# A change to a kernel

A Trainium2 kernel in Tile for eight cores. Each change is traced through the code before it is run; then its result is given, and at the end why.

## The inputs

From the reference program:

~~~python
D_MODEL = 1024
BATCH = 1
SEQ = 1024
DEPTH = 1
MIX_WIDTH = D_MODEL
GLA_WIDTH = MIX_WIDTH // 2
POOL_WIDTH = MIX_WIDTH - GLA_WIDTH
GLA_HEADS = 4
GLA_DV = GLA_WIDTH // GLA_HEADS
GLA_DK = GLA_DV // 2
GLA_KEY_WIDTH = GLA_HEADS * GLA_DK
GLA_GATE_RANK = 16
GLA_TAU = 16.0
GLA_CHUNK = 64
POOL_WINDOWS = (2, 4, 8, 16)
POOL_GROUPS = len(POOL_WINDOWS)
POOL_GROUP_WIDTH = POOL_WIDTH // POOL_GROUPS
PEER_HEADS = 8
PEER_NKEYS = 128
PEER_EXPERTS = PEER_NKEYS * PEER_NKEYS
PEER_QDIM = 256
PEER_HALF = PEER_QDIM // 2
PEER_TOPK = 16
PEER_TOKEN_BLOCK = 128
N_MOD = 6
EPS = 1e-6
IN_SIZES = (GLA_KEY_WIDTH, GLA_KEY_WIDTH, GLA_WIDTH, GLA_WIDTH, GLA_GATE_RANK, GLA_GATE_RANK, POOL_WIDTH)
IN_COLS = sum(IN_SIZES)
IN_SPLITS = tuple(int(s) for s in np.cumsum(IN_SIZES)[:-1])
kernel_name = "hybrid_gla_pool_peer_encoder_layer"
_drawn_inputs = setup_float32
def setup_float32(seed: int = 0) -> dict:
    key = jax.random.key(0)
    ks = jax.random.split(key, 24)
    L, D = DEPTH, D_MODEL
    f32 = jnp.float32
    def nrm(k, shape, scale):
        return jax.random.normal(k, shape, f32) * scale
    def gain(k, shape):
        return 1.0 + 0.01 * jax.random.normal(k, shape, f32)
    return {
        "x": jax.random.normal(ks[0], (BATCH, SEQ, D), f32),
        "c": jax.random.normal(ks[1], (BATCH, D), f32),
        "w_mod": nrm(ks[2], (L, D, N_MOD * D), 0.5 * D ** -0.5),
        "b_mod": nrm(ks[3], (L, N_MOD * D), 0.01),
        "g_pre_mix": gain(ks[4], (L, D)),
        "g_post_mix": gain(ks[5], (L, D)),
        "w_in": nrm(ks[6], (L, D, IN_COLS), D ** -0.5),
        "w_alpha_f": nrm(ks[7], (L, GLA_GATE_RANK, GLA_KEY_WIDTH), GLA_GATE_RANK ** -0.5),
        "b_alpha_f": nrm(ks[8], (L, GLA_KEY_WIDTH), 0.01),
        "w_alpha_b": nrm(ks[9], (L, GLA_GATE_RANK, GLA_KEY_WIDTH), GLA_GATE_RANK ** -0.5),
        "b_alpha_b": nrm(ks[10], (L, GLA_KEY_WIDTH), 0.01),
        "g_gla_head": gain(ks[11], (L, GLA_WIDTH)),
        "w_pool": nrm(ks[12], (L, POOL_GROUPS, POOL_GROUP_WIDTH, POOL_GROUP_WIDTH), POOL_GROUP_WIDTH ** -0.5),
        "pool_scale": gain(ks[13], (L, POOL_WIDTH)),
        "w_out": nrm(ks[14], (L, MIX_WIDTH, D), MIX_WIDTH ** -0.5),
        "g_pre_ffn": gain(ks[15], (L, D)),
        "g_post_ffn": gain(ks[16], (L, D)),
        "w_peer_q": nrm(ks[17], (L, D, PEER_HEADS * PEER_QDIM), D ** -0.5),
        "peer_sub_keys": nrm(ks[18], (L, PEER_HEADS, 2, PEER_NKEYS, PEER_HALF), PEER_HALF ** -0.5),
        "peer_u": nrm(ks[19], (L, PEER_EXPERTS, D), D ** -0.5),
        "peer_v": nrm(ks[20], (L, PEER_EXPERTS, D), PEER_HEADS ** -0.5),
    }
def setup_float32(seed=0):
    import zlib
    import numpy as np
    out = dict(_drawn_inputs(seed))
    spreads = {}
    factors = {'g_pre_mix': 2.835,
     'g_post_mix': 3.119,
     'b_alpha_f': 7.443,
     'b_alpha_b': 6.528,
     'g_gla_head': 4.303,
     'pool_scale': 3.539,
     'g_post_ffn': 8.0}
    for name, (base, spread) in spreads.items():
        noise = np.random.default_rng([zlib.crc32(name.encode()), seed]).standard_normal(out[name].shape)
        drawn = base * np.exp(spread * noise) if base else spread * noise
        out[name] = jnp.asarray(drawn.astype(out[name].dtype))
    for name, factor in factors.items():
        out[name] = (out[name] * factor).astype(out[name].dtype)
    return out
def setup_inputs():
    return {k: jnp.asarray(v).astype(jnp.bfloat16) for k, v in setup_float32(0).items()}
~~~

## The kernel

This version passes the check below. Parts that the changes do not touch are left out, as marked.

~~~python
import numpy as np
import concourse.bass as bass
from concourse import mybir
from concourse.kernels.custom_comms.mesh import (
    tile_mesh_allgather_device,
    tile_mesh_alltoall_device,
    tile_mesh_reducescatter_device,
)
A = mybir.AluOpType
AF = mybir.ActivationFunctionType
X = mybir.AxisListType.X
BF = mybir.dt.bfloat16
F32 = mybir.dt.float32
I32 = mybir.dt.int32
RG = [list(range(8))]
EPS = 1e-6
AXES = ("core_a", "core_b", "hbm")
DEBUG = False
def input_shard_spec():
    return {
        "c": (None, AXES),
        "w_mod": (None, AXES, None),
        "peer_u": (None, AXES, None),
        "peer_v": (None, AXES, None),
    }
def _bands():
    S = 1024
    out = np.zeros((4, 128, 5, 128), np.float32)
    for g, w in enumerate((2, 4, 8, 16)):
        full = np.zeros((S, S), np.float64)
        for t in range(S):
            lo, hi = max(t - w // 2, 0), min(t + w // 2, S)
            full[lo:hi, t] += 1.0 / (hi - lo)
            full[t, t] -= 1.0
        blk = lambda a, b: full[a * 128:(a + 1) * 128, b * 128:(b + 1) * 128]
        out[g, :, 0] = blk(0, 0)
        out[g, :, 1] = blk(3, 3)
        out[g, :, 2] = blk(7, 7)
        out[g, :, 3] = blk(2, 3)
        out[g, :, 4] = blk(4, 3)
    return out
def _gla_consts():
    j = np.arange(128)[:, None]
    i = np.arange(128)[None, :]
    same = (j // 64) == (i // 64)
    mf = 0.125 * (same & (j <= i)).astype(np.float32)
    mb = 0.125 * (same & (j > i)).astype(np.float32)
    cm = np.ones((128, 1024), np.float32)
    cm[:, ::64] = 0.0
    return np.concatenate([mf, mb, cm], axis=1)
def kernel(tc, ins, outs):
    nc = tc.nc
    V, S_, T, P, SY = nc.vector, nc.scalar, nc.tensor, nc.gpsimd, nc.sync
    out = outs[0]
    ENG = {mybir.EngineType.PE, mybir.EngineType.DVE, mybir.EngineType.Activation}
    streams = [0]
    def nxt():
        streams[0] += 1
        return ("s", streams[0] % 3)
    def dbg(name, ap):
        if DEBUG:
            d = nc.dram_tensor("dbg_" + name, list(ap.shape), ap.dtype)
            nc.gpsimd.dma_start(out=d[:], in_=ap)
# ... lines 64 to 68 left out
    with tc.sbuf_pool(name="base", bufs=1) as bp, \
            tc.tile_pool(name="dram", bufs=1, space=bass.MemoryType.DRAM) as dp:
        gdr = dp.tile([16, 128], F32, name="gdr")
        zbr = dp.tile([192, 1], F32, name="zbr")
        scr = dp.tile([1, 1], F32, name="scr")
        ident = bp.tile([128, 128], F32, name="ident")
        identb = bp.tile([128, 128], BF, name="identb")
        onesf = bp.tile([128, 128], F32, name="onesf")
        UT = bp.tile([128, 8, 16, 128], BF, name="UT")
        vcol = bp.tile([128, 88], F32, name="vcol")
        mv = bp.tile([128, 48], F32, name="mv")
        xo = bp.tile([128, 1024], BF, name="xo")
        gs2 = bp.tile([128, 8], F32, name="gs2")
        gc = bp.tile([128, 16], F32, name="gc")
        h2hi = bp.tile([128, 8, 128], BF, name="h2hi")
        rcvG = bp.tile([128, 8, 66], F32, name="rcvG")
        rcvP = bp.tile([128, 8, 64], F32, name="rcvP")
        iot = bp.tile([128, 128], I32, name="iot")
        x1 = bp.tile([128, 1024], F32, name="x1")
        G2 = bp.tile([128, 1024], F32, name="G2")
        G1 = bp.tile([128, 1024], F32, name="G1")
        v16 = bp.tile([128, 16, 16], F32, name="v16")
        h2a = bp.tile([128, 8, 1024], BF, name="h2a", tag="h2a")
        nh = bp.tile([128, 8], F32, name="nh")
        V.memset(nh[:], -0.5)
        epst = bp.tile([128, 1], F32, name="epst")
        V.memset(epst[:], EPS)
        V.memset(onesf[:], 1.0)
        P.affine_select(out=ident[:], in_=onesf[:], pattern=[[-1, 128]], compare_op=A.is_equal,
                        fill=0.0, base=0, channel_multiplier=1)
# ... lines 99 to 103 left out
        pz = pz_cm.__enter__()
        pa_cm = tc.sbuf_pool(name="p1a", bufs=1, side="right")
        pa = pa_cm.__enter__()
        man = tc.manual_schedule(engines=ENG)
        man.__enter__()
        payG = pz.tile([128, 8, 66], F32, name="payG")
        V.memset(payG[:, :, 64:66], 0.0)
        cT = pa.tile([128, 1], BF, name="cT")
        wm1 = pa.tile([128, 2048], BF, name="wm1")
        vra = pa.tile([56, 128], BF, name="vra")
        vrb = pz.tile([32, 128], BF, name="vrb")
        xn = [pa.tile([128, 2, 1024], BF, name=f"xn{i}") for i in range(4)]
        Wc = pz.tile([128, 8, 352], BF, name="Wc")
        wm2 = pz.tile([128, 4096], BF, name="wm2", tag="wm2")
        wAb = pz.tile([32, 128], BF, name="wAb")
        bab = pz.tile([128, 1], BF, name="bab")
        band = pz.tile([128, 5, 128], F32, name="band")
        glac = pz.tile([128, 1280], F32, name="glac")
        win = ins["w_in"][0].rearrange("(k p) n -> p k n", p=128)
        V.memset(wAb[:], 0.0)
        def vload(dst, names):
            r0 = 0
            for nm in names:
                n = ins[nm].shape[1] // 128
                SY.dma_start(out=dst[r0:r0 + n, :], in_=ins[nm][0, :].rearrange("(k p) -> k p", p=128))
                r0 += n
# ... lines 130 to 132 left out
        SY.dma_start(out=xn[0][:], in_=xv[:, 0])
        SY.dma_start(out=Wc[:, :, 320:352], in_=win[:, :, 1536:1568])
        vload(vra, ("g_pre_mix", "b_mod"))
        SY.dma_start(out=wAb[0:16, 0:64], in_=ins["w_alpha_f"][0][:, bass.ds(hd * 64, 64)])
        SY.dma_start(out=wAb[16:32, 64:128], in_=ins["w_alpha_b"][0][:, bass.ds(hd * 64, 64)])
        c32 = pz.tile([128, 1], F32, name="c32")
        cth = pz.tile([128, 1], F32, name="cth")
        chl = pz.tile([128, 2], BF, name="chl")
# ... lines 141 to 143 left out
        V.tensor_copy(chl[:, 0:1], c32[:])
        V.tensor_tensor(chl[:, 1:2], c32[:], chl[:, 0:1], A.subtract)
        modp = pz.tile([128, 48], F32, name="modp")
        mg1 = pz.tile([128, 8, 16], F32, name="mg1")
        mg2 = bp.tile([128, 8, 32], F32, name="mg2")
        def mod_part(wmt, o, n, dst):
            mps = ps1.tile([128, 512], F32, name="mps", tag="zn", bufs=2)
            for j in range(n):
                T.matmul(mps[:, 2 * j:2 * j + 2], wmt[:, j * 128:(j + 1) * 128], chl[:], start=True, stop=True)
            V.tensor_reduce(modp[:, o:o + n], mps[:, 0:2 * n].rearrange("p (j t) -> p j t", t=2), X, A.add)
            tile_mesh_allgather_device(tc, dst[:], modp[:, o:o + n], "R p f -> S p R f", replica_groups=RG, stream=nxt())
        def mod_sum(src, o, n):
            V.tensor_reduce(mv[:, o:o + n], src[:].rearrange("p R f -> p f R"), X, A.add)
            V.tensor_tensor(mv[:, o:o + n], mv[:, o:o + n], vcol[:, 8 + o:8 + o + n], A.add)
        mod_part(wm1, 0, 16, mg1)
        SY.dma_start(out=scr[:], in_=modp[0:1, 0:1])
        xT = pz.tile([128, 8, 1024], BF, name="xT", tag="xT")
        ssx = pz.tile([128, 8], F32, name="ssx")
        junk = pz.tile([128, 1024], BF, name="junk", tag="jk")
        def x_tile(i, evac=True):
            tp = ps1.tile([128, 1024], BF, name="tp", tag="tp", bufs=2)
            xi = xn[i // 2][:, i % 2, :]
            for k in range(8):
                T.transpose(tp[:, k * 128:(k + 1) * 128], xi[:, k * 128:(k + 1) * 128], identb[:])
            if evac:
                V.tensor_copy(xT[:, :, i * 128:(i + 1) * 128], tp[:].rearrange("p (k t) -> p k t", k=8))
            S_.activation(junk[:], xi, AF.Square, accum_out=ssx[:, i:i + 1])
            return tp
        SY.dma_start(out=xn[1][:], in_=xv[:, 1])
        SY.dma_start(out=xn[2][:], in_=xv[:, 2])
        SY.dma_start(out=xn[3][:], in_=xv[:, 3])
        SY.dma_start(out=Wc[:, :, 0:64], in_=win[:, :, bass.ds(hd * 64, 64)])
        SY.dma_start(out=Wc[:, :, 64:128], in_=win[:, :, bass.ds(hd * 64 + 256, 64)])
        SY.dma_start(out=Wc[:, :, 128:192], in_=win[:, :, bass.ds(pid * 64 + 512, 64)])
        SY.dma_start(out=Wc[:, :, 192:256], in_=win[:, :, bass.ds(pid * 64 + 1024, 64)])
        SY.dma_start(out=Wc[:, :, 256:320], in_=win[:, :, bass.ds(pid * 64 + 1568, 64)])
        SY.dma_start(out=bab[0:64, :], in_=ins["b_alpha_f"][0, bass.ds(hd * 64, 64)].unsqueeze(1))
        SY.dma_start(out=bab[64:128, :], in_=ins["b_alpha_b"][0, bass.ds(hd * 64, 64)].unsqueeze(1))
        SY.dma_start(out=glac[:], in_=glac_d[:, :])
        vload(vrb, ("g_post_mix", "g_pre_ffn", "g_post_ffn", "g_gla_head", "pool_scale"))
        SY.dma_start(out=wm2[:], in_=ins["w_mod"][0][:, 2048:6144])
        SY.dma_start(out=band[:], in_=bands_d[bass.ds(hd, 1), :, :, :].rearrange("o p a b -> (o p) a b"))
        SY.dma_start(out=xo[:], in_=ins["x"][0, bass.ds(pid * 128, 128), :])
        gsc = pz.tile([128, 8], F32, name="gsc")
        shl = pz.tile([128, 8, 2], BF, name="shl")
        Waf = pz.tile([128, 8, 32], F32, name="Waf", tag="g3")
        Wa = pz.tile([128, 8, 2, 32], BF, name="Wa")
        W2 = pz.tile([128, 8, 2, 320], BF, name="W2")
        wA4 = pz.tile([128, 128], BF, name="wA4")
        wA = pz.tile([32, 128], F32, name="wA")
        aHL = pz.tile([128, 1024], BF, name="aHL", tag="waT")
        rstdN = pz.tile([128, 8], F32, name="rstdN")
        rbc = pz.tile([128, 1024], F32, name="rbc")
        u = [ps1.tile([64, 512], F32, name=f"u{hf}", tag=f"A{hf}", bufs=1) for hf in range(2)]
        g = [None, None]
        def u_mm(hf):
            for k in range(8):
                T.matmul(u[hf][:], Wa[:, k].rearrange("p a b -> p (a b)"), xT[:, k, hf * 512:(hf + 1) * 512],
                         start=k == 0, stop=k == 7)
            sl = slice(hf * 512, (hf + 1) * 512)
            S_.activation(aHL[0:64, sl], u[hf][:], AF.Copy)
        def a_lo(hf):
            sl = slice(hf * 512, (hf + 1) * 512)
            V.tensor_tensor(aHL[64:128, sl], u[hf][:], aHL[0:64, sl], A.subtract)
        def g_mm(hf):
            g[hf] = ps1.tile([128, 512], F32, name="g", tag="tp", bufs=2)
            T.matmul(g[hf][:], wA4[:], aHL[:, hf * 512:(hf + 1) * 512], start=True, stop=True)
        def rstd_x(hf):
            c = slice(hf * 4, hf * 4 + 4)
            V.tensor_scalar(rstdN[:, c], ssx[:, c], 1.0 / 1024, EPS, A.mult, A.add)
            P.tensor_tensor(rstdN[:, c], rstdN[:, c], nh[:, c], A.pow)
        def rb_mm(hf):
            rb = ps1.tile([128, 512], F32, name="rb", tag="zn", bufs=2)
            for i in range(4):
                T.matmul(rb[:, i * 128:(i + 1) * 128], rstdN[:, hf * 4 + i:hf * 4 + i + 1].to_broadcast([128, 128]), ident[:],
                         start=True, stop=True)
            S_.activation(rbc[:, hf * 512:(hf + 1) * 512], rb[:], AF.Copy)
        x_tile(0)
        x_tile(1)
        vps = ps1.tile([128, 1024], BF, name="vps", tag="tp", bufs=2)
        T.transpose(vps[:, 0:56], vra[:], identb[0:56, 0:56])
        V.tensor_copy(vcol[:, 0:56], vps[:, 0:56])
        wps = ps1.tile([128, 512], F32, name="wps", tag="zn", bufs=2)
        for _ in range(8):
            T.matmul(wps[:], identb[:], xT[:, 0:4, 0:128], start=True, stop=True)
        for r in range(4):
            V.tensor_copy(wA4[32 * r:32 * r + 32, :], wAb[:])
        V.tensor_copy(wA[:], wAb[:])
        mod_sum(mg1, 0, 16)
        V.scalar_tensor_tensor(gsc[:], mv[:, 8:16], 1.0, vcol[:, 0:8], A.add, A.mult)
        V.tensor_tensor(Waf[:], Wc[:, :, 320:352], gsc[:].unsqueeze(2).to_broadcast([128, 8, 32]), A.mult)
        V.tensor_copy(Wa[:, :, 0, :], Waf[:])
        V.tensor_tensor(Wa[:, :, 1, :], Waf[:], Wa[:, :, 0, :], A.subtract)
        x_tile(2)
        x_tile(3)
        V.tensor_copy(shl[:, :, 0], mv[:, 0:8])
        V.tensor_tensor(shl[:, :, 1], mv[:, 0:8], shl[:, :, 0], A.subtract)
        rstd_x(0)
        u_mm(0)
        x_tile(4)
        x_tile(5)
        rb_mm(0)
        a_lo(0)
        x_tile(6)
        x_tile(7)
        rstd_x(1)
        for k in range(8):
            P.tensor_scalar(W2[:, k, 0, 0:128], Wc[:, k, 0:128], gsc[:, k:k + 1], None, A.mult)
        u_mm(1)
        g_mm(0)
        warm = pz.tile([128, 1], F32, name="warm")
        S_.activation(warm[:], nh[:, 0:1], AF.Softplus)
        zs_ = ps1.tile([128, 512], F32, name="zs_", tag="zn", bufs=2)
        for o, p, c0, c1 in ((0, 32, 320, 352), (2, 128, 0, 128), (4, 128, 128, 256), (6, 64, 256, 320)):
            for k in range(8):
                T.matmul(zs_[0:p, o:o + 2], Wc[:, k, c0:c1], shl[:, k, :], start=k == 0, stop=k == 7)
        za = pz.tile([32, 1], F32, name="za")
        zqd = pz.tile([128, 1], F32, name="zqd")
        zkd = pz.tile([128, 1], F32, name="zkd")
        zvd = pz.tile([128, 2], F32, name="zvd")
        ZB = pz.tile([128, 192], F32, name="ZB")
        a_lo(1)
        V.tensor_reduce(za[:], zs_[0:32, 0:2], X, A.add)
        for o in (0, 64):
            V.tensor_reduce(zqd[o:o + 64, :], zs_[0:64, 2:4], X, A.add)
# ... lines 269 to 271 left out
        SY.dma_start(out=zbr[0:128, :], in_=zvd[:, 0:1])
        SY.dma_start(out=zbr[128:192, :], in_=zvd[0:64, 1:2])
        SY.dma_start(out=ZB[:], in_=zbr[:, :].rearrange("a b -> b a").to_broadcast([128, 192]))
        for k in range(8):
            V.scalar_tensor_tensor(W2[:, k, 1, 0:128], Wc[:, k, 0:128], gsc[:, k:k + 1], W2[:, k, 0, 0:128], A.mult, A.subtract)
        g_mm(1)
        rb_mm(1)
        nba = pz.tile([128, 1], F32, name="nba")
        pa_cm.__exit__(None, None, None)
        pw_cm = tc.sbuf_pool(name="pw", bufs=1, side="right", reuse_waits="tile")
        pw = pw_cm.__enter__()
        wout = pw.tile([128, 8, 1024], BF, name="wout")
        wpool = pw.tile([128, 4, 128], BF, name="wpool")
        skT = pw.tile([128, 16, 128], BF, name="skT")
        sk = pw.tile([128, 16, 128], BF, name="sk")
        uv = ins["peer_u"][0].rearrange("(j p) d -> p j d", p=128)
        us = [pw.tile([128, 2, 1024], BF, name=f"us{n}") for n in range(4)]
        def u_load(j2):
            SY.dma_start(out=us[j2][:], in_=uv[:, 2 * j2:2 * j2 + 2, :])
# ... lines 291 to 299 left out
        def u_units(n, eng=None):
            for _ in range(n):
                if not units:
                    return
                j = units.pop(0)
                tp = ps1.tile([128, 1024], BF, name="tp", tag="tp", bufs=2)
                src = us[j // 2][:, j % 2, :] if j < 16 else sk[:, (j - 16) * 8:(j - 16) * 8 + 8, :].rearrange("p a b -> p (a b)")
                for k in range(8):
                    T.transpose(tp[:, k * 128:(k + 1) * 128], src[:, k * 128:(k + 1) * 128], identb[:])
                dst = UT[:, :, j, :] if j < 16 else skT[:, (j - 16) * 8:(j - 16) * 8 + 8, :]
                turn[0] += 1
                if eng == "A" or (eng is None and turn[0] % 2):
                    S_.activation(dst, tp[:].rearrange("p (k t) -> p k t", k=8), AF.Copy)
                else:
                    V.tensor_copy(dst, tp[:].rearrange("p (k t) -> p k t", k=8))
        zu = ps1.tile([128, 512], F32, name="zu", tag="zn", bufs=2)
        T.matmul(zu[:, 0:1], wA[:], za[:], start=True, stop=True)
        V.scalar_tensor_tensor(nba[:], zu[:, 0:1], -1.0, bab[:], A.mult, A.subtract)
        sp = pz.tile([128, 1024], F32, name="sp", tag="g1")
        Bc = pz.tile([128, 1024], F32, name="Bc", tag="Bc")
        eb = pz.tile([128, 1032], F32, name="eb", tag="g2")
        enb = pz.tile([128, 1024], F32, name="enb", tag="g3")
        for hf in range(2):
            sl = slice(hf * 512, (hf + 1) * 512)
            V.tensor_tensor(sp[:, sl], g[hf][:], rbc[:, sl], A.mult)
            S_.activation(sp[:, sl], sp[:, sl], AF.Softplus, scale=-1.0, bias=nba[:, 0:1])
        qk = ps1.tile([128, 1024], F32, name="qk", tag="B", bufs=1)
        def qk_mm(hf, hl, ks=range(8)):
            for k in ks:
                T.matmul(qk[:, hf * 512:(hf + 1) * 512], W2[:, k, hl, 0:128], xT[:, k, hf * 512:(hf + 1) * 512],
                         start=k + hl == 0, stop=k + hl == 8)
        qk_mm(0, 0)
        qk_mm(0, 1)
        for k in range(8):
            S_.activation(W2[:, k, 0, 128:320], Wc[:, k, 128:320], AF.Copy, scale=gsc[:, k:k + 1])
        for hf in range(2):
            sl = slice(hf * 512, (hf + 1) * 512)
            V.tensor_tensor_scan(Bc[0:64, sl], glac[0:64, 256:768], sp[0:64, sl], 0.0, A.mult, A.add)
            V.tensor_tensor_scan(Bc[64:128, sl][:, ::-1], glac[64:128, 256:768], sp[64:128, sl][:, ::-1], 0.0, A.mult, A.add)
        for k in range(8):
            V.scalar_tensor_tensor(W2[:, k, 1, 128:320], Wc[:, k, 128:320], gsc[:, k:k + 1], W2[:, k, 0, 128:320],
                                   A.mult, A.subtract)
        S_.activation(eb[:, 0:1024], Bc[:], AF.Exp, scale=-1.0 / 16)
        S_.activation(enb[:], Bc[:], AF.Exp, scale=1.0 / 16)
        mod_part(wm2, 16, 32, mg2)
        vpb = ps1.tile([128, 1024], BF, name="vpb", tag="tp", bufs=2)
        T.transpose(vpb[:, 0:32], vrb[:], identb[0:32, 0:32])
        qk_mm(1, 0)
        qk_mm(1, 1)
        zN = pz.tile([128, 8, 192], F32, name="zN")
        def z_tile(i):
            zn = ps1.tile([128, 512], F32, name="zn", tag="zn", bufs=2)
            for k in range(8):
                for hl in range(2):
                    T.matmul(zn[:, 0:192], xT[:, k, i * 128:(i + 1) * 128], W2[:, k, hl, 128:320],
                             start=k + hl == 0, stop=k + hl == 8)
            if i < 6:
                S_.activation(zN[:, i, :], zn[:, 0:192], AF.Copy, scale=rstdN[:, i:i + 1])
                P.tensor_tensor(zN[:, i, :], zN[:, i, :], ZB[:], A.add)
            else:
                V.scalar_tensor_tensor(zN[:, i, :], zn[:, 0:192], rstdN[:, i:i + 1], ZB[:], A.mult, A.add)
        q2 = pz.tile([128, 1024], F32, name="q2")
        k2 = pz.tile([128, 1024], F32, name="k2")
        gam = pz.tile([128, 16], F32, name="gam")
        gz = pz.tile([128, 16], F32, name="gz")
        for dst, o in ((k2, 64), (q2, 0)):
            for hf in range(2):
                sl = slice(hf * 512, (hf + 1) * 512)
                V.tensor_tensor(dst[o:o + 64, sl], qk[o:o + 64, sl], rbc[o:o + 64, sl], A.mult)
        z_tile(0)
        S_.activation(k2[0:64, :], k2[64:128, :], AF.Copy)
        z_tile(1)
        S_.activation(q2[64:128, :], q2[0:64, :], AF.Copy)
        z_tile(2)
        ebv = eb[:, 0:1024].rearrange("p (n c) -> p n c", c=64)
# ... lines 375 to 380 left out
        ke = pz.tile([128, 1024], F32, name="ke", tag="g1")
# ... lines 382 to 384 left out
        V.tensor_copy(vcol[:, 56:88], vpb[:, 0:32])
        mod_sum(mg2, 16, 32)
        V.tensor_tensor(gc[:, 0:8], mv[:, 16:24], vcol[:, 56:64], A.mult)
        V.tensor_tensor(gc[:, 8:16], mv[:, 40:48], vcol[:, 72:80], A.mult)
        V.scalar_tensor_tensor(gs2[:], mv[:, 32:40], 1.0, vcol[:, 64:72], A.add, A.mult)
        keN = pz.tile([128, 8, 128], F32, name="keN", tag="Bc")
        for hf in range(2):
            kp = ps1.tile([128, 512], F32, name="kp", tag="tp", bufs=2)
            for i in range(4):
                T.transpose(kp[:, i * 128:(i + 1) * 128], ke[:, (hf * 4 + i) * 128:(hf * 4 + i + 1) * 128], ident[:])
            S_.activation(keN[:, hf * 4:hf * 4 + 4, :].rearrange("p a b -> p (a b)"), kp[:], AF.Copy, scale=0.125)
        u_units(1, "A")
        z_tile(3)
        bandb = pz.tile([128, 2, 5, 128], BF, name="bandb", tag="Wu")
        pzb = pz.tile([128, 2, 8, 64], BF, name="pzb", tag="waT")
        P.tensor_copy(bandb[:, 0], band[:])
        P.tensor_tensor(bandb[:, 1], band[:], bandb[:, 0], A.subtract)
        z_tile(4)
        Ust = pz.tile([128, 1024], F32, name="Ust", tag="g3")
        U2 = ps1.tile([128, 2, 8, 64], F32, name="U2", tag="B", bufs=1)
        U2b = [ps1.tile([128, 2, 64], F32, name=f"U2b{e}", tag=f"A{e}", bufs=1) for e in range(2)]
        GS = pz.tile([128, 2, 8, 128], F32, name="GS", tag="wm2")
        sc, t2 = GS[:, 0], GS[:, 1]
        def scores(hf):
            sf = ps1.tile([128, 4, 128], F32, name="sf", tag="tp", bufs=2)
            sb = ps1.tile([128, 4, 128], F32, name="sb", tag="tp", bufs=2)
            for i in range(4):
                sl = slice((hf * 4 + i) * 128, (hf * 4 + i + 1) * 128)
                T.matmul(sf[:, i, :], k2[0:64, sl], q2[0:64, sl], start=True, stop=True)
                T.matmul(sb[:, i, :], k2[64:128, sl], q2[64:128, sl], start=True, stop=True)
            hs = slice(hf * 4, hf * 4 + 4)
            V.tensor_tensor(sc[:, hs, :], sf[:], glac[:, None, 0:128].to_broadcast([128, 4, 128]), A.mult)
            V.tensor_tensor(t2[:, hs, :], sb[:], glac[:, None, 128:256].to_broadcast([128, 4, 128]), A.mult)
        def u2_mm(i):
            for e in range(2):
                o = e * 64
                T.matmul(U2[:, e, i, :] if i < 6 else U2b[e][:, i - 6, :], keN[o:o + 64, i, :], zN[o:o + 64, i, 0:64], start=True, stop=True)
        scores(0)
        for i in range(4):
            u2_mm(i)
        gt = ps1.tile([128, 512], F32, name="gt", tag="tp", bufs=2)
        T.transpose(gt[0:16, 0:128], gc[:], ident[:])
        gct = pz.tile([16, 128], F32, name="gct", tag="jk")
        S_.activation(gct[:], gt[0:16, 0:128], AF.Copy)
        SY.dma_start(out=gdr[:], in_=gct[:])
        SY.dma_start(out=G1[:], in_=gdr[0:8, :].flatten().unsqueeze(0).to_broadcast([128, 1024]))
# ... lines 431 to 445 left out
        GB = pz.tile([128, 4, 1024], F32, name="GB", tag="xT")
        Sx = pz.tile([128, 1032], F32, name="Sx", tag="g2")
        th = GB[:, 2, 0:512].rearrange("p (a b) -> p a b", a=8)
        osq = GB[:, 2, 512:1024].rearrange("p (a b) -> p a b", a=8)
        gz3 = GB[:, 3, :].rearrange("p (v n) -> p v n", n=16)
        S_.activation(gz3, gz[:, None, :].to_broadcast([128, 64, 16]), AF.Copy)
        gzf = GB[:, 3, :]
        for e in range(2):
            V.tensor_copy(Us4[:, :, 6:8, e], U2b[e][:].rearrange("p i v -> p v i"))
        S_.activation(pzb[:, 0], zN[:, :, 128:192], AF.Copy)
        P.tensor_tensor(pzb[:, 1], zN[:, :, 128:192], pzb[:, 0], A.subtract)
        V.tensor_tensor_scan(Sx[0:64, 2:1026], gzf[0:64, :], Us[0:64, :], 0.0, A.mult, A.add)
        V.tensor_tensor_scan(Sx[64:128, 0:1024][:, ::-1], gzf[64:128, ::-1], Us[64:128, ::-1], 0.0, A.mult, A.add)
        O = ps1.tile([128, 8, 64], F32, name="O", tag="zn", bufs=2)
# ... lines 460 to 462 left out
        payP = pz.tile([128, 8, 64], F32, name="payP", tag="jk")
        pp = ps1.tile([128, 8, 64], F32, name="pp", tag="zn", bufs=2)
        first = [True]
        def band_mm(i, m, src, last=False):
            prods = ((0, 0), (0, 1), (1, 0)) if m in (0, 2) else ((0, 0), (0, 1))
            for n, (bh, zh) in enumerate(prods):
                T.matmul(pp[:, i, :], bandb[:, bh, m, :], pzb[:, zh, src, :], start=first[0],
                         stop=last and n == len(prods) - 1)
                first[0] = False
        for i in range(8):
            band_mm(i, 0 if i == 0 else (2 if i == 7 else 1), i)
            if i > 0:
                band_mm(i, 3, i - 1, last=i == 7)
            if i < 7:
                band_mm(i, 4, i + 1)
        S_.activation(payP[:], pp[:], AF.Copy)
        tile_mesh_alltoall_device(tc, rcvP[:], payP[:], replica_groups=RG, stream=nxt())
        S_.activation(th, zN[:, :, 64:128], AF.Tanh, scale=0.5)
        V.scalar_tensor_tensor(th, th, 1.0, zN[:, :, 64:128], A.add, A.mult)
        for i in range(8):
            for e in range(2):
                n = 2 * i + e
                rows = slice(64 if n == 0 else 0, 64 if n == 15 else 128)
                T.matmul(O[e * 64:e * 64 + 64, i, :], q2[rows, n * 64:n * 64 + 64],
                         Sx[rows, n + 1:n + 1 + 1024 - 15:16], start=False, stop=i == 7)
# ... lines 488 to 494 left out
        wq = p2.tile([128, 8, 2048], BF, name="wq")
        us += [p2.tile([128, 2, 1024], BF, name=f"us{n}") for n in range(4, 8)]
# ... lines 497 to 502 left out
        mh = p2.tile([128, 8, 128], BF, name="mh")
        ml = p2.tile([128, 8, 128], BF, name="ml")
        ph = p2.tile([128, 4, 128], BF, name="ph")
        pl = p2.tile([128, 4, 128], BF, name="pl")
        junk = p2.tile([128, 1024], BF, name="junk2")
        hp = p2.tile([128, 2, 512], F32, name="hp")
        def split(dst, src, scales):
            for f in range(4):
                if f < 2:
                    S_.activation(hp[:, dst, f * 128:(f + 1) * 128], src[0][:, f, :], AF.Copy,
                                  scale=vcol[:, scales + f:scales + f + 1])
                else:
                    V.tensor_scalar(hp[:, dst, f * 128:(f + 1) * 128], src[1][:, f - 2, :],
                                    vcol[:, scales + f:scales + f + 1], None, A.mult)
            d = mh[:, dst * 4:dst * 4 + 4, :].rearrange("p a b -> p (a b)")
            V.tensor_copy(d, hp[:, dst, :])
            V.tensor_tensor(ml[:, dst * 4:dst * 4 + 4, :].rearrange("p a b -> p (a b)"), hp[:, dst, :], d, A.subtract)
        tpl = ps1.tile([128, 4, 128], F32, name="tpl", tag="tp", bufs=2)
        for f in range(4):
            T.transpose(tpl[:, f, :], rcvP[:, 2 * f:2 * f + 2, :].rearrange("p a b -> p (a b)"), ident[:])
        S_.activation(ph[:], tpl[:], AF.Copy)
        V.tensor_tensor(pl[:], tpl[:], ph[:], A.subtract)
        yt = [ps1.tile([128, 2, 128], F32, name="yt", tag="zn", bufs=2) for _ in range(2)]
        for g in range(4):
            T.matmul(yt[g // 2][:, g % 2, :], wpool[:, g, :], ph[:, g, :], start=True, stop=False)
            T.matmul(yt[g // 2][:, g % 2, :], wpool[:, g, :], pl[:, g, :], start=False, stop=True)
        split(1, yt, 84)
        del yt
        u_units(1, "A")
        mx = [ps1.tile([128, 512], F32, name=f"mx{hf}", tag=f"A{hf}", bufs=1) for hf in range(2)]
        def mix(fs, hf, start, stop):
            for hl in range(2):
                for f in fs:
                    T.matmul(mx[hf][:], (mh, ml)[hl][:, f, :], wout[:, f, hf * 512:(hf + 1) * 512],
                             start=start and f == fs[0] and hl == 0, stop=stop and f == fs[-1] and hl == 1)
        mix((4, 5, 6, 7), 0, True, False)
        rsh = p2.tile([128, 4], F32, name="rsh")
        rv = rcvG[:].rearrange("p (h e) f -> p h e f", e=2)
        onN = p2.tile([128, 4, 2, 64], F32, name="onN")
# ... lines 542 to 545 left out
        ton = [ps1.tile([128, 2, 128], F32, name="ton", tag="zn", bufs=2) for _ in range(2)]
        for f in range(4):
            T.transpose(ton[f // 2][:, f % 2, :], onN[:, f, :, :].rearrange("p a b -> p (a b)"), ident[:])
        mix((4, 5, 6, 7), 1, True, False)
        split(0, ton, 80)
        del ton
        sm = p2.tile([128, 8], F32, name="sm")
        def rstd(dst, a):
            V.tensor_tensor(dst, sm[:, a:a + 1], sm[:, a + 1:a + 2], A.add)
            V.tensor_scalar(dst, dst, 1.0 / 1024, EPS, A.mult, A.add)
            P.tensor_tensor(dst, dst, nh[:, 0:1], A.pow)
        mg = p2.tile([128, 1024], F32, name="mg")
        for hf in range(2):
            sl = slice(hf * 512, (hf + 1) * 512)
            mix((0, 1, 2, 3), hf, False, True)
            S_.activation(junk[:, sl], mx[hf][:], AF.Square, accum_out=sm[:, hf:hf + 1])
            if hf:
                rstd(sm[:, 2:3], 0)
            V.tensor_tensor(mg[:, sl], mx[hf][:], G1[:, sl], A.mult)
        u_units(2, "A")
        for hf in range(2):
            sl = slice(hf * 512, (hf + 1) * 512)
            V.scalar_tensor_tensor(x1[:, sl], mg[:, sl], sm[:, 2:3], xo[:, sl], A.mult, A.add)
            S_.activation(junk[:, sl], x1[:, sl], AF.Square, accum_out=sm[:, 4 + hf:5 + hf])
        u_units(1, "V")
        rstd(sm[:, 6:7], 4)
        u_units(3, "A")
        h2n = p2.tile([128, 1024], F32, name="h2n")
        h2lo = p2.tile([128, 8, 128], BF, name="h2lo")
        h2f = p2.tile([128, 8, 128], F32, name="h2f")
        th2s = []
        for hf in range(2):
            V.tensor_scalar(h2n[:, hf * 512:(hf + 1) * 512], x1[:, hf * 512:(hf + 1) * 512], sm[:, 6:7], None, A.mult)
            th2 = ps1.tile([128, 4, 128], F32, name="th2", tag="zn", bufs=2)
# ... lines 580 to 582 left out
            for i in range(4):
                k = hf * 4 + i
                if hf == 0:
                    S_.activation(h2hi[:, k, :], th2[:, i, :], AF.Identity, scale=gs2[:, k:k + 1], bias=mv[:, 24 + k:25 + k])
                else:
                    V.tensor_scalar(h2hi[:, k, :], th2[:, i, :], gs2[:, k:k + 1], mv[:, 24 + k:25 + k], A.mult, A.add)
        tile_mesh_allgather_device(tc, h2a[:].rearrange("p k (R t) -> p k R t", R=8), h2hi[:],
                                   "R p k t -> S p k R t", replica_groups=RG, stream=nxt())
        for hf in range(2):
            for i in range(4):
                k = hf * 4 + i
                if hf == 0:
                    S_.activation(h2f[:, k, :], th2s[hf][:, i, :], AF.Identity, scale=gs2[:, k:k + 1], bias=mv[:, 24 + k:25 + k])
                else:
                    V.tensor_scalar(h2f[:, k, :], th2s[hf][:, i, :], gs2[:, k:k + 1], mv[:, 24 + k:25 + k], A.mult, A.add)
        del th2s, th2
        V.tensor_tensor(h2lo[:], h2f[:], h2hi[:], A.subtract)
        dbg("x1", x1[:]); dbg("h2hi", h2hi[:]); dbg("h2lo", h2lo[:])
        u_units(2, "A")
        sP = p2.tile([128, 16, 128], I32, name="sP")
        sF = sP[:].bitcast(F32)
        qhl = {}
        def s_mm(g):
            qh, ql = qhl[g]
            spn = ps1.tile([128, 4, 128], F32, name="spn", tag="tp", bufs=2)
            for m in range(4):
                T.matmul(spn[:, m, :], qh[:, m, :], skT[:, g * 4 + m, :], start=True, stop=False)
                T.matmul(spn[:, m, :], ql[:, m, :], skT[:, g * 4 + m, :], start=False, stop=True)
            V.scalar_tensor_tensor(sP[:, g * 4:g * 4 + 4, :], spn[:].bitcast(I32), -128,
                                   iot[:, None, :].to_broadcast([128, 4, 128]), A.bitwise_and, A.bitwise_or)
            for r in range(g * 4, g * 4 + 4):
                tmp = p2.tile([128, 128], F32, name="tmp", bufs=2)
# ... lines 615 to 617 left out
        for g in range(4):
            qp = ps1.tile([128, 4, 128], F32, name="qp", tag="zn", bufs=2)
            for m in range(4):
                for hl, k in [(0, k) for k in range(8)] + ([(1, k) for k in range(8)] if g else []):
                    T.matmul(qp[:, m, :], wq[:, k, (g * 4 + m) * 128:(g * 4 + m + 1) * 128],
                             (h2hi, h2lo)[hl][:, k, :], start=k + hl == 0 and (g > 0 or m == 0), stop=k + hl == 8)
# ... lines 624 to 631 left out
            qh = p2.tile([128, 4, 128], BF, name="qh", bufs=2)
            ql = p2.tile([128, 4, 128], BF, name="ql", bufs=2)
# ... lines 634 to 642 left out
        with tc.sbuf_pool(name="p3", bufs=1, reuse_waits="tile") as p3, tc.psum_pool(name="ps3", bufs=1, reuse_waits="tile") as ps3, \
                tc.sbuf_pool(name="pv", bufs=1, side="right", reuse_waits="tile") as pv, \
                tc.manual_schedule(engines=ENG | {mybir.EngineType.Pool}):
            Vt = pv.tile([128, 16, 1024], BF, name="Vt")
# ... lines 647 to 649 left out
            Ag = p3.tile([128, 8, 16, 128], BF, name="Ag")
            i1T = p3.tile([128, 128], BF, name="i1T")
            i2T = p3.tile([128, 128], BF, name="i2T")
            gT = p3.tile([128, 128], BF, name="gT")
            ablk = [(hf, j) for hf in range(2) for j in range(16)]
            def a_blocks(n):
                for _ in range(n):
                    if not ablk:
                        return
                    hf, j = ablk.pop(0)
                    pa_ = ps3.tile([128, 4, 128], F32, name="pa_", tag="pa", bufs=4)
                    for k in range(8):
                        T.matmul(pa_[:].rearrange("p a b -> p (a b)"), UT[:, k, j, :], h2a[:, k, hf * 512:(hf + 1) * 512],
                                 start=k == 0, stop=k == 7)
                    S_.activation(Ag[:, hf * 4:hf * 4 + 4, j, :], pa_[:], AF.Gelu)
            a_blocks(8)
            with tc.sbuf_pool(name="pt", bufs=1, reuse_waits="tile") as pt:
                ix = pt.tile([128, 16, 16], I32, name="ix")
                ixf = pt.tile([128, 8, 2, 16], F32, name="ixf")
# ... lines 669 to 672 left out
                cand = pt.tile([128, 8, 50], F32, name="cand")
                code = pt.tile([128, 8, 50], F32, name="code")
# ... lines 675 to 681 left out
                c8 = pt.tile([128, 8, 16], F32, name="c8")
                ct = pt.tile([128, 8, 50], F32, name="ct")
                def top16(dst, src):
                    for h in range(8):
                        V.max(dst[:, h, 0:8], src[:, h, :])
                        V.match_replace(ct[:, h, :], dst[:, h, 0:8], src[:, h, :], -3.0e38)
                        V.max(dst[:, h, 8:16], ct[:, h, :])
                pos = pt.tile([128, 50], F32, name="pos")
                posk = pt.tile([128, 50], F32, name="posk")
# ... lines 691 to 693 left out
                ex = pt.tile([128, 8, 50], F32, name="ex")
                c1 = pt.tile([128, 8, 1], F32, name="c1")
# ... lines 696 to 700 left out
                msk = pt.tile([128, 8, 50], F32, name="msk")
# ... lines 702 to 705 left out
                kx = pt.tile([128, 8, 16], F32, name="kx")
                kg = pt.tile([128, 8, 16], F32, name="kg")
                top16(kx, code[:])
                top16(kg, ex[:])
                ki = pt.tile([128, 8, 16], I32, name="ki")
                kj = pt.tile([128, 3, 128], I32, name="kj")
# ... lines 712 to 716 left out
                i12 = pt.tile([128, 3, 128], BF, name="i12")
                V.tensor_copy(i12[:, 0:2, :], kj[:, 0:2, :])
                pf = pt.tile([128, 8, 16], F32, name="pf")
                V.tensor_copy(pf[:].rearrange("p a b -> p (a b)"), kj[:, 2, :])
                V.tensor_tensor(kg[:], kg[:], pf[:], A.subtract)
                zs = pt.tile([128, 8], F32, name="zs")
# ... lines 723 to 726 left out
                ep = ps3.tile([128, 1024], BF, name="ep", tag="pg", bufs=2)
# ... lines 728 to 734 left out
            NP, CH = 4, 16
            with tc.sbuf_pool(name="pe", bufs=1, reuse_waits="tile") as pe:
                Gr = [pe.tile([128, 8, 16, 32], BF, name=f"Gr{n}") for n in range(NP)]
                def c_mul(pn, hf, jh):
                    sel = (slice(None), slice(hf * 4, hf * 4 + 4), slice(jh * 8, jh * 8 + 8))
                    a = Ag[sel + (slice(pn * 32, pn * 32 + 32),)]
                    V.tensor_tensor(a, a, Gr[pn][sel], A.mult)
                with tc.sbuf_pool(name="pg", bufs=1, reuse_waits="tile") as pg:
                    io3 = pg.tile([128, 128, CH], BF, name="io3")
                    P.iota(io3[:], pattern=[[1, 128], [0, CH]], base=0, channel_multiplier=0,
                           allow_small_or_imprecise_dtypes=True)
                    for pn in range(NP):
# ... lines 747 to 749 left out
                        Gs = pg.tile([128, 8, 16, 32], BF, name="Gs", bufs=2)
                        for q in range(32 // CH):
                            t0 = pn * 32 + q * CH
                            bsh = [128, 128, CH]
                            E1 = pg.tile(bsh, BF, name="E1", bufs=2)
                            E2 = pg.tile(bsh, BF, name="E2", bufs=2)
# ... lines 756 to 758 left out
                            for b in range(CH // 4):
# ... lines 760 to 763 left out
                                gq = ps3.tile([128, 4, 128], F32, name="gq", tag="pg", bufs=2)
# ... lines 765 to 779 left out
                with tc.sbuf_pool(name="py", bufs=1, reuse_waits="tile") as py:
                    ob = py.tile([128, 1024], BF, name="ob")
                    sm2 = py.tile([128, 4], F32, name="sm2")
                    jk = py.tile([128, 1024], BF, name="jk")
                    ov = out[0].rearrange("(r p) d -> p r d", p=128)
                    YT = [py.tile([128, 2048], BF, name=f"YT{n}") for n in range(2)]
                    r4s = [py.tile([128, 4, 256], F32, name=f"r4{n}") for n in range(2)]
                    rbs = [py.tile([128, 256], BF, name=f"rb{n}") for n in range(2)]
                    yg = py.tile([128, 1024], F32, name="yg")
                    x1t = py.tile([64, 256], F32, name="x1t")
                    G2t = py.tile([64, 256], F32, name="G2t")
                    ygt = py.tile([64, 256], F32, name="ygt")
                    obt = py.tile([64, 256], BF, name="obt")
                    blk = py.tile([64, 64], F32, name="blk")
# ... lines 794 to 797 left out
                    CHK = ((0, 64), (64, 32), (96, 16), (112, 16))
                    G0 = Gr[0][:].rearrange("p s j t -> p (s j t)")
                    G1_ = Gr[1][:].rearrange("p s j t -> p (s j t)")
                    PIECE = {(0, 0): (0, 4, G0[:, 0:2048]), (0, 1): (4, 4, G0[:, 2048:4096]),
# ... lines 802 to 805 left out
                    def b_piece(c, q, after=None, then=None):
                        t0, n = CHK[c]
                        d0, nd, r = PIECE[c, q]
                        Y = YT[turnY[0] % 2][:, 0:8 * nd * n].rearrange("p (s a t) -> p s a t", s=8, t=n)
                        Yt = YT[turnY[0] % 2][:, 0:8 * nd * n].rearrange("p (s t a) -> p s t a", s=8, t=n)
                        turnY[0] += 1
                        for a in range(nd):
                            dt = d0 + a if c < 3 else 2 * a + q
                            yp = ps3.tile([128, 512], F32, name="yp", tag="pa", bufs=4)
# ... lines 815 to 823 left out
                    def tree(c, q):
                        d0, nd, r = PIECE[c, q]
                        w = nd * CHK[c][1]
                        r4, rb = r4s[q % 2], rbs[q % 2]
                        f = r.rearrange("p (s f) -> p s f", s=8)
                        V.tensor_tensor(r4[:, :, 0:w], f[:, 0:4], f[:, 4:8], A.add)
                        V.tensor_tensor(r4[:, 0:2, 0:w], r4[:, 0:2, 0:w], r4[:, 2:4, 0:w], A.add)
                        V.tensor_tensor(rb[:, 0:w], r4[:, 0, 0:w], r4[:, 1, 0:w], A.add)
# ... lines 832 to 847 left out
                    def finish(c):
                        t0, n = CHK[c]
                        ts = slice(t0, t0 + n)
                        for dq in range(2):
                            sl = slice(dq * 512, (dq + 1) * 512)
                            S_.activation(jk[ts, sl], y2[dq][ts], AF.Square, accum_out=sm2[ts, dq:dq + 1])
                            V.tensor_tensor(yg[ts, sl], y2[dq][ts], G2[ts, sl], A.mult)
                        V.tensor_tensor(sm2[ts, 2:3], sm2[ts, 0:1], sm2[ts, 1:2], A.add)
                        S_.activation(sm2[ts, 3:4], sm2[ts, 2:3], AF.Sqrt, scale=1.0 / 1024, bias=epst[ts, 0:1])
                        V.reciprocal(sm2[ts, 3:4], sm2[ts, 3:4])
                        V.scalar_tensor_tensor(ob[ts], yg[ts], sm2[ts, 3:4], x1[ts], A.mult, A.add)
                    def send(c):
                        t0, n = CHK[c]
                        ts = slice(t0, t0 + n)
                        oa = bp.tile([128, 8, 1024], BF, name="oa", tag="h2a")
                        tile_mesh_allgather_device(tc, oa[ts], ob[ts], "R p f -> S p R f", replica_groups=RG, stream=nxt())
                        SY.dma_start(out=ov[ts], in_=oa[ts])
                    y2 = [ps3.tile([128, 512], F32, name=f"y2{dq}", tag=f"y2{dq}", bufs=1) for dq in range(2)]
# ... lines 866 to 877 left out
                    y3 = ps3.tile([128, 256], F32, name="y3", tag="pg", bufs=2)
                    sq = ps3.tile([64, 1], F32, name="sq", tag="pg", bufs=2)
# ... lines 880 to 888 left out
                    ot = py.tile([64, 8, 256], BF, name="ot")
# ... lines 890 to 897 left out
~~~

## The check

Each version is built for the chip and then run in the instruction-level simulator with its race detector on. The run must end, and the outputs must be finite and agree with the reference within bounds. A version can fail by a data race, a semaphore race, a deadlock, NaN or inf, wrong values, a read of memory that it has not written, or a refusal by the build. The simulator fills memory that was never written with NaN and refuses most reads of bytes that still belong to an earlier tile. Tile gives a tile its slot at its first write; tiles of one tag take their slots in the order in which the code first writes them, while other ready work may be reordered; a deadlock over slots is found when the kernel is built.

## Change 1, to the kernel above

~~~diff
--- before.py
+++ after.py
@@ -104,7 +104,7 @@
         pz = pz_cm.__enter__()
         pa_cm = tc.sbuf_pool(name="p1a", bufs=1, side="right")
         pa = pa_cm.__enter__()
-        man = tc.manual_schedule(engines=ENG)
+        man = tc.manual_schedule(engines=ENG | {mybir.EngineType.Pool})
         man.__enter__()
         payG = pz.tile([128, 8, 66], F32, name="payG")
         V.memset(payG[:, :, 64:66], 0.0)
@@ -160,15 +160,15 @@
         xT = pz.tile([128, 8, 1024], BF, name="xT", tag="xT")
         ssx = pz.tile([128, 8], F32, name="ssx")
         junk = pz.tile([128, 1024], BF, name="junk", tag="jk")
-        def x_tile(i, evac=True):
+        def x_tile(i, before=None):
             tp = ps1.tile([128, 1024], BF, name="tp", tag="tp", bufs=2)
             xi = xn[i // 2][:, i % 2, :]
             for k in range(8):
                 T.transpose(tp[:, k * 128:(k + 1) * 128], xi[:, k * 128:(k + 1) * 128], identb[:])
-            if evac:
-                V.tensor_copy(xT[:, :, i * 128:(i + 1) * 128], tp[:].rearrange("p (k t) -> p k t", k=8))
             S_.activation(junk[:], xi, AF.Square, accum_out=ssx[:, i:i + 1])
-            return tp
+            if before:
+                before()
+            V.tensor_copy(xT[:, :, i * 128:(i + 1) * 128], tp[:].rearrange("p (k t) -> p k t", k=8))
         SY.dma_start(out=xn[1][:], in_=xv[:, 1])
         SY.dma_start(out=xn[2][:], in_=xv[:, 2])
         SY.dma_start(out=xn[3][:], in_=xv[:, 3])
@@ -200,8 +200,8 @@
             for k in range(8):
                 T.matmul(u[hf][:], Wa[:, k].rearrange("p a b -> p (a b)"), xT[:, k, hf * 512:(hf + 1) * 512],
                          start=k == 0, stop=k == 7)
-            sl = slice(hf * 512, (hf + 1) * 512)
-            S_.activation(aHL[0:64, sl], u[hf][:], AF.Copy)
+        def a_hi(hf):
+            S_.activation(aHL[0:64, hf * 512:(hf + 1) * 512], u[hf][:], AF.Copy)
         def a_lo(hf):
             sl = slice(hf * 512, (hf + 1) * 512)
             V.tensor_tensor(aHL[64:128, sl], u[hf][:], aHL[0:64, sl], A.subtract)
@@ -224,7 +224,7 @@
         T.transpose(vps[:, 0:56], vra[:], identb[0:56, 0:56])
         V.tensor_copy(vcol[:, 0:56], vps[:, 0:56])
         wps = ps1.tile([128, 512], F32, name="wps", tag="zn", bufs=2)
-        for _ in range(8):
+        for _ in range(5):
             T.matmul(wps[:], identb[:], xT[:, 0:4, 0:128], start=True, stop=True)
         for r in range(4):
             V.tensor_copy(wA4[32 * r:32 * r + 32, :], wAb[:])
@@ -235,21 +235,27 @@
         V.tensor_copy(Wa[:, :, 0, :], Waf[:])
         V.tensor_tensor(Wa[:, :, 1, :], Waf[:], Wa[:, :, 0, :], A.subtract)
         x_tile(2)
-        x_tile(3)
+        x_tile(3, before=lambda: rstd_x(0))
         V.tensor_copy(shl[:, :, 0], mv[:, 0:8])
         V.tensor_tensor(shl[:, :, 1], mv[:, 0:8], shl[:, :, 0], A.subtract)
-        rstd_x(0)
-        u_mm(0)
         x_tile(4)
         x_tile(5)
+        u_mm(0)
+        x_tile(6)
+        x_tile(7, before=lambda: rstd_x(1))
+        a_hi(0)
+        a_lo(0)
         rb_mm(0)
-        a_lo(0)
-        x_tile(6)
-        x_tile(7)
-        rstd_x(1)
+        u_mm(1)
         for k in range(8):
-            P.tensor_scalar(W2[:, k, 0, 0:128], Wc[:, k, 0:128], gsc[:, k:k + 1], None, A.mult)
-        u_mm(1)
+            if k < 4:
+                P.tensor_scalar(W2[:, k, 0, 0:128], Wc[:, k, 0:128], gsc[:, k:k + 1], None, A.mult)
+            else:
+                S_.activation(W2[:, k, 0, 0:128], Wc[:, k, 0:128], AF.Copy, scale=gsc[:, k:k + 1])
+            V.scalar_tensor_tensor(W2[:, k, 1, 0:128], Wc[:, k, 0:128], gsc[:, k:k + 1], W2[:, k, 0, 0:128], A.mult, A.subtract)
+        a_hi(1)
+        a_lo(1)
+        rb_mm(1)
         g_mm(0)
         warm = pz.tile([128, 1], F32, name="warm")
         S_.activation(warm[:], nh[:, 0:1], AF.Softplus)
@@ -262,7 +268,6 @@
         zkd = pz.tile([128, 1], F32, name="zkd")
         zvd = pz.tile([128, 2], F32, name="zvd")
         ZB = pz.tile([128, 192], F32, name="ZB")
-        a_lo(1)
         V.tensor_reduce(za[:], zs_[0:32, 0:2], X, A.add)
         for o in (0, 64):
             V.tensor_reduce(zqd[o:o + 64, :], zs_[0:64, 2:4], X, A.add)
@@ -272,10 +277,7 @@
         SY.dma_start(out=zbr[0:128, :], in_=zvd[:, 0:1])
         SY.dma_start(out=zbr[128:192, :], in_=zvd[0:64, 1:2])
         SY.dma_start(out=ZB[:], in_=zbr[:, :].rearrange("a b -> b a").to_broadcast([128, 192]))
-        for k in range(8):
-            V.scalar_tensor_tensor(W2[:, k, 1, 0:128], Wc[:, k, 0:128], gsc[:, k:k + 1], W2[:, k, 0, 0:128], A.mult, A.subtract)
         g_mm(1)
-        rb_mm(1)
         nba = pz.tile([128, 1], F32, name="nba")
         pa_cm.__exit__(None, None, None)
         pw_cm = tc.sbuf_pool(name="pw", bufs=1, side="right", reuse_waits="tile")
@@ -336,12 +338,13 @@
             sl = slice(hf * 512, (hf + 1) * 512)
             V.tensor_tensor_scan(Bc[0:64, sl], glac[0:64, 256:768], sp[0:64, sl], 0.0, A.mult, A.add)
             V.tensor_tensor_scan(Bc[64:128, sl][:, ::-1], glac[64:128, 256:768], sp[64:128, sl][:, ::-1], 0.0, A.mult, A.add)
+            if hf == 0:
+                mod_part(wm2, 16, 32, mg2)
         for k in range(8):
             V.scalar_tensor_tensor(W2[:, k, 1, 128:320], Wc[:, k, 128:320], gsc[:, k:k + 1], W2[:, k, 0, 128:320],
                                    A.mult, A.subtract)
         S_.activation(eb[:, 0:1024], Bc[:], AF.Exp, scale=-1.0 / 16)
         S_.activation(enb[:], Bc[:], AF.Exp, scale=1.0 / 16)
-        mod_part(wm2, 16, 32, mg2)
         vpb = ps1.tile([128, 1024], BF, name="vpb", tag="tp", bufs=2)
         T.transpose(vpb[:, 0:32], vrb[:], identb[0:32, 0:32])
         qk_mm(1, 0)
~~~

### Trace

1. The hunks, in order.
   - `man` gains `mybir.EngineType.Pool`, so Pool's instructions in this section follow code order.
   - `x_tile` loses `evac` and its return value and gains `before`. Square into `ssx` now precedes the copy of `tp` into `xT`.
   - `u_mm` loses its ACT copy, which becomes `a_hi` (`aHL[0:64]`, PSUM tags A0 and A1).
   - The `wps` loop goes from 8 to 5 matmuls (tag zn).
   - The middle is reordered: `rstd_x`, `u_mm`, `a_hi`, `a_lo`, `rb_mm`. W2's high half for q/k is split between Pool (k 0-3) and ACT (k 4-7), and its low half is moved up.
   - The late `a_lo(1)`, low-half loop and `rb_mm(1)` are removed from their old places.
   - `mod_part(wm2, 16, 32, mg2)` moves between the two scan trips (tag zn, `modp[:, 16:48]`, `mg2`).

2. Pool in code order: can Pool block on something that comes later in the code? The printed Pool work in order is: pow of `rstd_x(0)`, pow of `rstd_x(1)`, four `P.tensor_scalar(W2[:, k, 0, 0:128], ...)`, the ZB adds of `z_tile(0)` to `z_tile(2)`, `bandb` copy and subtract, the later ZB adds, the `pzb` subtract, and the pows of `rstd`. Each takes inputs written earlier in the code: `gsc` after `mod_sum(mg1, 0, 16)`, `zN` by the ACT line just above, `pzb[:, 0]` by the ACT line just above. A code-ordered queue whose inputs all lie earlier has no cycle from data; slots can still make one (steps 3 and 4). Pool instructions inside the collectives or the left-out ranges are not shown. The later section already runs `ENG | {mybir.EngineType.Pool}` around `send`, which contains an allgather, so that combination is at least built in this file.

3. Tag tp, two slots. First writes: tile 0 in slot 0, tile 1 in 1, `vps` in 0, tile 2 in 1, tile 3 in 0, tile 4 in 1, 5 in 0, 6 in 1, 7 in 0, `g[0]` in 1, `g[1]` in 0. Does any first write precede, on PE, the release of the tile two back?
   - Tile 4 needs tile 2's DVE copy, which is in `x_tile(2)`.
   - Tile 5 needs tile 3's copy, which now sits behind `rstd_x(0)` on DVE. That DVE `tensor_scalar` waits on ACT's Square of tile 3, and Square reads only `xn`. No PE work is needed, so the copy proceeds.
   - Tile 7's copy sits behind `rstd_x(1)`, which waits on Square of tiles 4-7. ACT's queue at that point holds Squares only, because `a_hi(0)` was moved to after `x_tile(7, ...)`. That closes too.
   - `g[0]` needs tile 6's copy, earlier on DVE; `g[1]` needs tile 7's copy, also earlier. The readers of `g` are in the `sp` loop. Lines 291-299 between are left out and unchanged, and the relative tp sequence is the old one.

4. Tag zn, two slots. The old sequence was mps, wps, rb0, zs_, rb1, zu, mps, zn. The new one is mps(0), wps(1), rb0(0), rb1(1), zs_(0), zu(1), second mps(0), `z_tile(0)`(1).
   - rb0 waits for the DVE reduce of the first `mps`, before `x_tile(0)`. rb1 waits only for `wps`, which has no reader.
   - zs_ waits for rb0's ACT copy to `rbc[:, 0:512]`. On ACT that follows `a_hi(0)`, whose input is `u_mm(0)`, already on PE ahead.
   - zu waits for rb1's ACT copy, which follows the four ACT W2 writes and `a_hi(1)`. The W2 writes need `gsc` and `Wc`; `a_hi(1)` needs `u_mm(1)`. On PE `rb_mm(1)` stands before zs_, so no circle forms.
   - The second mps takes zs_'s slot after the reduces into `za`, `zqd` and lines 269-271, all earlier on DVE. `z_tile(0)` waits for `nba`'s read of zu, also earlier.

   The order swap leaves every release behind earlier code.

5. Does `rstd_x(0)` read an `ssx` column too early? `before()` runs after `S_.activation(junk[:], xi, AF.Square, accum_out=ssx[:, i:i + 1])` with i = 3, and the slice is columns 0:4, so tiles 0, 1, 2, 3 are all written. For i = 7 the slice is 4:8. `rb_mm(0)` comes after `x_tile(7)`, so it reads columns 0-3 after Pool's pow; `rb_mm(1)` reads 4-7. The file no longer prints any use of `x_tile`'s return value or `evac`; all eight calls are visible.

6. `xT` against `u_mm`. `u_mm(0)` reads columns 0:512, written by tiles 0-3; it follows tile 5. `u_mm(1)` reads 512:1024, written by tiles 4-7, and follows tile 7. The five `wps` matmuls read columns 0:128 from tile 0 and feed nothing.

7. Was every `u_mm` given its `a_hi`? Half 0: `u_mm(0)`, `a_hi(0)`, `a_lo(0)`, `g_mm(0)`. Half 1: `u_mm(1)`, `a_hi(1)`, `a_lo(1)`, `g_mm(1)`. `g_mm` multiplies all 128 rows of `aHL`, rows 0-63 from ACT and 64-127 from DVE, both before it. `a_lo` subtracts the `aHL[0:64]` written by the same half's `a_hi`. ACT and DVE both read the bank of `u[hf]`; could they collide? `a_lo` depends on `a_hi`'s output, so those two reads are ordered in time.

8. W2, q/k half. Trip k = 0: Pool writes `W2[:, 0, 0, 0:128]`, DVE computes `Wc*gsc - W2[:, 0, 0]` into `W2[:, 0, 1, 0:128]`. Trip k = 3 is the last on Pool; k = 4 to 7 use ACT Copy with `scale=gsc[:, k:k + 1]`. Each low part follows its high part and subtracts whatever rounding that engine stored, so high plus low still stands for the product. Operands are all SBUF, so Pool touches no PSUM, and ACT takes a per-partition pointer scale as the Trainium skill says ACTIVATE does; the same form is already used for columns 128:320. `qk_mm(0, 0)` and `qk_mm(0, 1)` come later than all eight trips. Writers of 128:320 remain separate and later.

   DVE waits in this loop for Pool's four multiplies and ACT's four; Pool waits only for `gsc`, ACT for nothing from DVE later than `gsc`. No cycle.

9. `mod_part(wm2, ...)` after scan trip 0. PE order is unchanged: after `qk_mm(0, 1)`, before `vpb` and `qk_mm(1, 0)`. On DVE it puts the reduce between the scans; the reduce waits for PE's mps, which needs `wm2` from a DMA, `chl`, and the slot from step 4. PE at that point waits on nothing DVE has after the reduce: `qk_mm(0, *)` uses W2 columns 0:128, finished in step 8. `nxt()` calls keep their sequence, since no other collective lies in the passed-over span. `modp[:, 16:48]` is disjoint from the first part's 0:16. `GS`, which reuses tag wm2, is written much later, and `mod_sum(mg2, 16, 32)` still comes after.

10. Removed waits. The late `a_lo(1)`, low-half loop and `rb_mm(1)` all reappear earlier, none duplicated. `rbc` halves 0 and 1 are both written before the `sp` loop. The `xn` readers all precede `pa_cm.__exit__`. No buffer grows, so space is unaffected. `aHL` (tag waT) is fully read by `g_mm(1)` before `pzb` takes the slot.

11. Weighing. No fault appears in the printed lines. The riskiest new arrangement is DVE waiting for ACT's Square inside `x_tile(3)` and `x_tile(7)` while PE needs the following copy; it closes because Square reads only `xn` and `a_hi(0)` lies after `x_tile(7, before=lambda: rstd_x(1))`. What remains is hidden Pool work inside the collectives, now held in code order. The forecast is a pass.

Verdict before the run: it passes the check (chance of passing: 84 in 100).

### Result

The version passed the check.

## Why change 1 passed

A near version read memory that it had not written, or went out of bounds:

~~~text
concourse.bass_interp.WorkerFailure: Worker process crashed during simulation: 2 (exit code 1), 4 (exit code 1), 5 (exit code 1), 6 (exit code 1), 8 (exit code 1)
Worker 2 raised RuntimeError: Attempt to read data for sbuf tensor ssx_209 (id: 48) accessed memory that's partially uninitialized
(The other workers' errors are in this exception's `raised`, and on stderr.)
~~~

From that version to this one:

~~~diff
--- before.py
+++ after.py
@@ -161,13 +161,13 @@
         ssx = pz.tile([128, 8], F32, name="ssx")
         junk = pz.tile([128, 1024], BF, name="junk", tag="jk")
-        def x_tile(i, evac=True):
+        def x_tile(i, before=None):
             tp = ps1.tile([128, 1024], BF, name="tp", tag="tp", bufs=2)
             xi = xn[i // 2][:, i % 2, :]
             for k in range(8):
                 T.transpose(tp[:, k * 128:(k + 1) * 128], xi[:, k * 128:(k + 1) * 128], identb[:])
-            if evac:
-                V.tensor_copy(xT[:, :, i * 128:(i + 1) * 128], tp[:].rearrange("p (k t) -> p k t", k=8))
             S_.activation(junk[:], xi, AF.Square, accum_out=ssx[:, i:i + 1])
-            return tp
+            if before:
+                before()
+            V.tensor_copy(xT[:, :, i * 128:(i + 1) * 128], tp[:].rearrange("p (k t) -> p k t", k=8))
         SY.dma_start(out=xn[1][:], in_=xv[:, 1])
         SY.dma_start(out=xn[2][:], in_=xv[:, 2])
@@ -236,6 +236,5 @@
         V.tensor_tensor(Wa[:, :, 1, :], Waf[:], Wa[:, :, 0, :], A.subtract)
         x_tile(2)
-        rstd_x(0)
-        x_tile(3)
+        x_tile(3, before=lambda: rstd_x(0))
         V.tensor_copy(shl[:, :, 0], mv[:, 0:8])
         V.tensor_tensor(shl[:, :, 1], mv[:, 0:8], shl[:, :, 0], A.subtract)
@@ -244,6 +243,5 @@
         u_mm(0)
         x_tile(6)
-        rstd_x(1)
-        x_tile(7)
+        x_tile(7, before=lambda: rstd_x(1))
         a_hi(0)
         a_lo(0)
~~~

The easiest place to break was the statistic. `rstd_x(0)` reads four columns at once, `ssx[:, 0:4]`, and column 3 exists only after tile 3's `S_.activation(junk[:], xi, AF.Square, accum_out=ssx[:, i:i + 1])`. The rule, from the code and the message, is that all four Squares must precede that read in the code; here Tile makes the read wait for no write that comes later.

The near version called `rstd_x(0)` between `x_tile(2)` and `x_tile(3)`, with columns 0 to 2 of the slice written and column 3 not. Its message, "ssx_209 ... partially uninitialized", fits that; the only printed reader of `ssx` is `V.tensor_scalar(rstdN[:, c], ssx[:, c], ...)` in `rstd_x`. `rstd_x(1)` before `x_tile(7)` had the same fault for column 7, which the message does not separate.

Here `before()` stands directly after the Square inside the same `x_tile`, so `before=lambda: rstd_x(0)` sees columns 0 to 3 and `before=lambda: rstd_x(1)` columns 4 to 7. The copy to `xT` now queues behind that read on DVE, yet Square needs only `xn`, and `a_hi(0)` comes after `x_tile(7, ...)` on ACT, so no cycle forms.

On a chip. No chip run of this version is shown, and a pass in the simulator leaves that open.

The trace in hindsight. The forecast was right. Step 5 decided it: columns 0:4 and 4:8 are complete when `before()` runs. Step 3 closed the new DVE wait.

Step 2 is false in "the ZB adds of `z_tile(0)` to `z_tile(2)`, `bandb` copy": `z_tile(3)` also stands before `P.tensor_copy(bandb[:, 0], band[:])`, so four tiles precede it.

Step 8 is false in "Pool waits only for `gsc`, ACT for nothing from DVE later than `gsc`". In order, Pool's multiplies follow the pow of `rstd_x(1)`, and ACT's follow `a_hi(0)` and the `rbc` copy; these need, among others, `Wa`, `xT` from tile 2 on and the `rstd_x` products, which DVE writes after `gsc` but before the loop, so no cycle.

Step 2 left Pool work inside the collectives unseen; the pass settles that it builds and runs in code order.

To carry over. When a reduction's reader is moved among the tiles that fill its columns, count the columns its slice reads and check that the last one's writer stands before it in the code, then check that the earlier position holds up no queue in a cycle.
